# Start-up and layer-entry schedule: input semaphores, release of modulation pairs in the ring, order of first norm, modulation halves and first weight splits

A Trainium2 kernel in raw Bass, reviewed for correctness before it was run.

## The reference

~~~python
import math
import jax, jax.numpy as jnp
from jax import lax
import numpy as np
D_MODEL = 1024
BATCH = 1
SEQ = 256
DEPTH = 2
GRID_W = 64
CTX_LEN = 256
HEAD_DIM = 64
ROPE_THETA = 10000.0
NORM_EPS = 1e-6
NEG_INF = -1e30
A_HEADS = 8
A_KV_HEADS = 2
A_WINDOW = 128
A_BLOCK = 128
B_HEADS = 8
NA_ROWS = 8
NA_COLS = 16
NA_COL_BLOCK = 16
NA_BAND = 32
C_HEADS = 4
C_VDIM = 2 * HEAD_DIM
C_BLOCK = 128
PEER_HEADS = 8
PEER_KEYS = 128
PEER_TOPK = 16
PEER_QDIM = 256
N_EXPERTS = PEER_KEYS * PEER_KEYS
PEER_CHUNK = 128
A_Q_W = A_HEADS * HEAD_DIM
A_KV_W = A_KV_HEADS * HEAD_DIM
B_W = B_HEADS * HEAD_DIM
C_QK_W = C_HEADS * 2 * HEAD_DIM
C_V_W = C_HEADS * C_VDIM
IN_SPLITS = (A_Q_W, A_KV_W, A_KV_W, B_W, B_W, B_W, C_QK_W, C_QK_W, C_V_W, D_MODEL, D_MODEL, D_MODEL)
IN_W = 6912
kernel_name = "hybrid_dit_gqa_natten_diffattn_peer"
def rms_norm(x, g):
    xf = x.astype(jnp.float32)
    y = xf * lax.rsqrt(jnp.mean(xf * xf, axis=-1, keepdims=True) + NORM_EPS)
    return (y * g.astype(jnp.float32)).astype(x.dtype)
def split_cols(p):
    idx = np.cumsum(np.array(IN_SPLITS))[:-1].tolist()
    return jnp.split(p, idx, axis=-1)
def axial_rope(n):
    t = jnp.arange(n, dtype=jnp.int32)
    row = (t // GRID_W).astype(jnp.float32)
    col = (t % GRID_W).astype(jnp.float32)
    n_freq = HEAD_DIM // 4
    inv = ROPE_THETA ** (-jnp.arange(n_freq, dtype=jnp.float32) / n_freq)
    ang = jnp.concatenate([row[:, None] * inv, col[:, None] * inv], axis=-1)
    return jnp.cos(ang), jnp.sin(ang)
def apply_rope(x, cos, sin):
    half = HEAD_DIM // 2
    xf = x.astype(jnp.float32)
    x1, x2 = xf[..., :half], xf[..., half:]
    cs, sn = cos[None, :, None, :], sin[None, :, None, :]
    return jnp.concatenate([x1 * cs - x2 * sn, x2 * cs + x1 * sn], axis=-1).astype(x.dtype)
def project_heads(h, w, rope):
    p = split_cols(h @ w)
    B, n = h.shape[:2]
    aq = p[0].reshape(B, n, A_HEADS, HEAD_DIM)
    ak = p[1].reshape(B, n, A_KV_HEADS, HEAD_DIM)
    av = p[2].reshape(B, n, A_KV_HEADS, HEAD_DIM)
    bq = p[3].reshape(B, n, B_HEADS, HEAD_DIM)
    bk = p[4].reshape(B, n, B_HEADS, HEAD_DIM)
    bv = p[5].reshape(B, n, B_HEADS, HEAD_DIM)
    cq = p[6].reshape(B, n, C_HEADS * 2, HEAD_DIM)
    ck = p[7].reshape(B, n, C_HEADS * 2, HEAD_DIM)
    cv = p[8].reshape(B, n, C_HEADS, C_VDIM)
    if rope is not None:
        cos, sin = rope
        aq, ak = apply_rope(aq, cos, sin), apply_rope(ak, cos, sin)
        cq, ck = apply_rope(cq, cos, sin), apply_rope(ck, cos, sin)
    cq = cq.reshape(B, n, C_HEADS, 2, HEAD_DIM)
    ck = ck.reshape(B, n, C_HEADS, 2, HEAD_DIM)
    return {"aq": aq, "ak": ak, "av": av, "bq": bq, "bk": bk, "bv": bv,
            "cq": cq, "ck": ck, "cv": cv, "ga": p[9], "gb": p[10], "gc": p[11]}
def context_attention(q, k, v, sink=None):
    B, L, H, D = q.shape
    G = k.shape[2]
    R = H // G
    qg = q.reshape(B, L, G, R, D)
    s = jnp.einsum('blgrd,bmgd->bgrlm', qg, k).astype(jnp.float32) * (D ** -0.5)
    if sink is not None:
        sk = jnp.broadcast_to(sink.reshape(G, R, 1, 1).astype(jnp.float32), s.shape[:-1] + (1,))
        s = jnp.concatenate([s, sk], axis=-1)
    p = jax.nn.softmax(s, axis=-1)[..., :L].astype(v.dtype)
    return jnp.einsum('bgrlm,bmgd->blgrd', p, v).reshape(B, L, H * D)
def window_gqa_latent(q, k, v, kc, vc, sink):
    B, N = q.shape[:2]
    L = kc.shape[1]
    nb = N // A_BLOCK
    G, R = A_KV_HEADS, A_HEADS // A_KV_HEADS
    scale = HEAD_DIM ** -0.5
    qb = q.reshape(B, nb, A_BLOCK, G, R, HEAD_DIM)
    def band(t):
        tp = jnp.pad(t, ((0, 0), (A_BLOCK, A_BLOCK), (0, 0), (0, 0))).reshape(B, nb + 2, A_BLOCK, G, HEAD_DIM)
        return jnp.concatenate([tp[:, :-2], tp[:, 1:-1], tp[:, 2:]], axis=2)
    kb, vb = band(k), band(v)
    nk = 3 * A_BLOCK
    qpos = jnp.arange(nb)[:, None] * A_BLOCK + jnp.arange(A_BLOCK)[None, :]
    kpos = jnp.arange(nb)[:, None] * A_BLOCK - A_BLOCK + jnp.arange(nk)[None, :]
    valid = ((jnp.abs(qpos[:, :, None] - kpos[:, None, :]) <= A_WINDOW)
             & (kpos[:, None, :] >= 0) & (kpos[:, None, :] < N))
    s_loc = jnp.einsum('bnqgrd,bnkgd->bgrnqk', qb, kb).astype(jnp.float32) * scale
    s_loc = jnp.where(valid, s_loc, NEG_INF)
    s_ctx = jnp.einsum('bnqgrd,blgd->bgrnql', qb, kc).astype(jnp.float32) * scale
    sk = jnp.broadcast_to(sink.reshape(G, R, 1, 1, 1).astype(jnp.float32), s_loc.shape[:-1] + (1,))
    p = jax.nn.softmax(jnp.concatenate([s_loc, s_ctx, sk], axis=-1), axis=-1).astype(v.dtype)
    o = (jnp.einsum('bgrnqk,bnkgd->bnqgrd', p[..., :nk], vb)
         + jnp.einsum('bgrnql,blgd->bnqgrd', p[..., nk:nk + L], vc))
    return o.reshape(B, N, A_HEADS * HEAD_DIM)
def na_column_tables():
    n_cb = GRID_W // NA_COL_BLOCK
    band0 = np.clip(np.arange(n_cb) * NA_COL_BLOCK - NA_COLS // 2, 0, GRID_W - NA_BAND)
    kcol = band0[:, None] + np.arange(NA_BAND)[None, :]
    qcol = np.arange(n_cb)[:, None] * NA_COL_BLOCK + np.arange(NA_COL_BLOCK)[None, :]
    cstart = np.clip(qcol - NA_COLS // 2, 0, GRID_W - NA_COLS)
    valid = (kcol[:, None, :] >= cstart[:, :, None]) & (kcol[:, None, :] < cstart[:, :, None] + NA_COLS)
    dc = np.clip(kcol[:, None, :] - qcol[:, :, None], -(NA_COLS - 1), NA_COLS - 1) + NA_COLS - 1
    return jnp.asarray(kcol), jnp.asarray(valid), jnp.asarray(dc)
def neighborhood_latent(q, k, v, kc, vc, rpb):
    B, N = q.shape[:2]
    rows = N // GRID_W
    kr = min(NA_ROWS, rows)
    n_cb = GRID_W // NA_COL_BLOCK
    H, D = B_HEADS, HEAD_DIM
    scale = D ** -0.5
    kcol, valid, dc = na_column_tables()
    qg = q.reshape(B, rows, GRID_W, H, D)
    kg = k.reshape(B, rows, GRID_W, H, D)
    vg = v.reshape(B, rows, GRID_W, H, D)
    nloc = kr * NA_BAND
    def row_step(r):
        rs = jnp.clip(r - kr // 2, 0, rows - kr)
        kw = lax.dynamic_slice_in_dim(kg, rs, kr, axis=1)[:, :, kcol]
        vw = lax.dynamic_slice_in_dim(vg, rs, kr, axis=1)[:, :, kcol]
        qr = lax.dynamic_index_in_dim(qg, r, axis=1, keepdims=False).reshape(B, n_cb, NA_COL_BLOCK, H, D)
        s = jnp.einsum('bnqhd,bknjhd->bhnqkj', qr, kw).astype(jnp.float32) * scale
        dr = rs + jnp.arange(kr) - r + NA_ROWS - 1
        bias = rpb[:, dr[None, None, :, None], dc[:, :, None, :]].astype(jnp.float32)
        s = jnp.where(valid[:, :, None, :], s + bias, NEG_INF)
        s_c = jnp.einsum('bnqhd,blhd->bhnql', qr, kc).astype(jnp.float32) * scale
        logits = jnp.concatenate([s.reshape(B, H, n_cb, NA_COL_BLOCK, nloc), s_c], axis=-1)
        p = jax.nn.softmax(logits, axis=-1).astype(v.dtype)
        p_loc = p[..., :nloc].reshape(B, H, n_cb, NA_COL_BLOCK, kr, NA_BAND)
        o = (jnp.einsum('bhnqkj,bknjhd->bnqhd', p_loc, vw)
             + jnp.einsum('bhnql,blhd->bnqhd', p[..., nloc:], vc))
        return o.reshape(B, GRID_W, H * D)
    o = lax.map(row_step, jnp.arange(rows, dtype=jnp.int32))
    return jnp.moveaxis(o, 0, 1).reshape(B, N, H * D)
def diff_lambda(lam, lam_init):
    lf = lam.astype(jnp.float32)
    return jnp.exp(jnp.sum(lf[0] * lf[1])) - jnp.exp(jnp.sum(lf[2] * lf[3])) + lam_init
def diff_attention_block(qb, k, v, lam):
    s = jnp.einsum('bqhmd,bkhmd->bhmqk', qb, k).astype(jnp.float32) * (HEAD_DIM ** -0.5)
    p = jax.nn.softmax(s, axis=-1)
    a = (p[:, :, 0] - lam * p[:, :, 1]).astype(v.dtype)
    return jnp.einsum('bhqk,bkhd->bqhd', a, v)
def diff_attention_latent(q, k, v, kc, vc, lam):
    B, N = q.shape[:2]
    nb = N // C_BLOCK
    kall = jnp.concatenate([k, kc], axis=1)
    vall = jnp.concatenate([v, vc], axis=1)
    qb = jnp.moveaxis(q.reshape(B, nb, C_BLOCK, C_HEADS, 2, HEAD_DIM), 1, 0)
    o = lax.map(lambda t: diff_attention_block(t, kall, vall, lam), qb)
    return jnp.moveaxis(o, 0, 1).reshape(B, N, C_HEADS, C_VDIM)
def diff_head_norm(o, g, lam_init):
    B, n = o.shape[:2]
    y = rms_norm(o, g.reshape(C_HEADS, C_VDIM)) * (1.0 - lam_init)
    return y.reshape(B, n, C_V_W)
def merge_branches(hd, ya, yb, yc, wa, wb, wc, wo):
    m = (jax.nn.sigmoid(hd["ga"]) * (ya @ wa) + jax.nn.sigmoid(hd["gb"]) * (yb @ wb)
         + jax.nn.sigmoid(hd["gc"]) * (yc @ wc))
    return m @ wo
def peer_ffn(h, wq, keys, u, v):
    shp = h.shape
    t = h.reshape(-1, PEER_CHUNK, shp[-1])
    def chunk(tc):
        q = (tc @ wq).reshape(PEER_CHUNK, PEER_HEADS, 2, PEER_QDIM // 2)
        s = jnp.einsum('thpd,hpkd->thpk', q, keys).astype(jnp.float32)
        sv, si = lax.top_k(s, PEER_TOPK)
        cand_s = (sv[:, :, 0, :, None] + sv[:, :, 1, None, :]).reshape(PEER_CHUNK, PEER_HEADS, PEER_TOPK * PEER_TOPK)
        cand_i = (si[:, :, 0, :, None] * PEER_KEYS + si[:, :, 1, None, :]).reshape(PEER_CHUNK, PEER_HEADS, PEER_TOPK * PEER_TOPK)
        top_s, pos = lax.top_k(cand_s, PEER_TOPK)
        e = jnp.take_along_axis(cand_i, pos, axis=-1)
        g = jax.nn.softmax(top_s, axis=-1)
        act = jax.nn.gelu(jnp.einsum('thkd,td->thk', u[e], tc).astype(jnp.float32), approximate=False)
        return jnp.einsum('thk,thkd->td', (g * act).astype(tc.dtype), v[e])
    return lax.map(chunk, t).reshape(shp)
def setup_inputs(seed: int = 0) -> dict:
    key = jax.random.key(seed)
    ks = jax.random.split(key, 24)
    D = D_MODEL
    def nrm(k, shape, s):
        return jax.random.normal(k, shape, jnp.float32) * s
    return {
        "x": nrm(ks[0], (BATCH, SEQ, D), 1.0),
        "c": nrm(ks[1], (BATCH, D), 1.0),
        "ctx": nrm(ks[2], (BATCH, CTX_LEN, D), 1.0),
        "c_ctx": nrm(ks[3], (D,), 1.0),
        "w_mod": nrm(ks[4], (DEPTH, D, 6 * D), 0.5 * D ** -0.5),
        "b_mod": nrm(ks[5], (DEPTH, 6 * D), 0.01),
        "g_norm1": 1.0 + nrm(ks[6], (DEPTH, D), 0.05),
        "g_norm2": 1.0 + nrm(ks[7], (DEPTH, D), 0.05),
        "w_in": nrm(ks[8], (DEPTH, D, IN_W), D ** -0.5),
        "a_sink": nrm(ks[9], (DEPTH, A_HEADS), 0.5),
        "b_rpb": nrm(ks[10], (DEPTH, B_HEADS, 2 * NA_ROWS - 1, 2 * NA_COLS - 1), 0.1),
        "c_lambda": nrm(ks[11], (DEPTH, 4, HEAD_DIM), 0.1),
        "c_subln": 1.0 + nrm(ks[12], (DEPTH, C_V_W), 0.05),
        "w_branch_a": nrm(ks[13], (DEPTH, A_Q_W, D), A_Q_W ** -0.5),
        "w_branch_b": nrm(ks[14], (DEPTH, B_W, D), B_W ** -0.5),
        "w_branch_c": nrm(ks[15], (DEPTH, C_V_W, D), C_V_W ** -0.5),
        "w_out": nrm(ks[16], (DEPTH, D, D), D ** -0.5),
        "peer_wq": nrm(ks[17], (DEPTH, D, PEER_HEADS * PEER_QDIM), D ** -0.5),
        "peer_keys": nrm(ks[18], (DEPTH, PEER_HEADS, 2, PEER_KEYS, PEER_QDIM // 2), (PEER_QDIM // 2) ** -0.5),
        "peer_u": nrm(ks[19], (DEPTH, N_EXPERTS, D), D ** -0.5),
        "peer_v": nrm(ks[20], (DEPTH, N_EXPERTS, D), PEER_HEADS ** -0.5),
        "g_final": 1.0 + nrm(ks[21], (D,), 0.05),
    }
def reference(x, c, ctx, c_ctx, w_mod, b_mod, g_norm1, g_norm2, w_in, a_sink, b_rpb, c_lambda,
              c_subln, w_branch_a, w_branch_b, w_branch_c, w_out, peer_wq, peer_keys, peer_u,
              peer_v, g_final):
    N = x.shape[1]
    rope = axial_rope(N)
    xc = ctx
    for l in range(DEPTH):
        last = l == DEPTH - 1
        lam_init = 0.8 - 0.6 * math.exp(-0.3 * l)
        lam = diff_lambda(c_lambda[l], lam_init)
        mod = (jax.nn.silu(c) @ w_mod[l] + b_mod[l])[:, None, :]
        mod_c = jax.nn.silu(c_ctx) @ w_mod[l] + b_mod[l]
        sh1, sc1, gt1, sh2, sc2, gt2 = jnp.split(mod, 6, axis=-1)
        sh1c, sc1c, gt1c, sh2c, sc2c, gt2c = jnp.split(mod_c, 6, axis=-1)
        h = rms_norm(x, g_norm1[l]) * (1.0 + sc1) + sh1
        hc = rms_norm(xc, g_norm1[l]) * (1.0 + sc1c) + sh1c
        lat = project_heads(h, w_in[l], rope)
        con = project_heads(hc, w_in[l], None)
        ya = window_gqa_latent(lat["aq"], lat["ak"], lat["av"], con["ak"], con["av"], a_sink[l])
        yb = neighborhood_latent(lat["bq"], lat["bk"], lat["bv"], con["bk"], con["bv"], b_rpb[l])
        yc = diff_head_norm(diff_attention_latent(lat["cq"], lat["ck"], lat["cv"], con["ck"], con["cv"], lam),
                            c_subln[l], lam_init)
        x = x + gt1 * merge_branches(lat, ya, yb, yc, w_branch_a[l], w_branch_b[l], w_branch_c[l], w_out[l])
        h2 = rms_norm(x, g_norm2[l]) * (1.0 + sc2) + sh2
        x = x + gt2 * peer_ffn(h2, peer_wq[l], peer_keys[l], peer_u[l], peer_v[l])
        if not last:
            ya_c = context_attention(con["aq"], con["ak"], con["av"], a_sink[l])
            yb_c = context_attention(con["bq"], con["bk"], con["bv"])
            yc_c = diff_head_norm(diff_attention_block(con["cq"], con["ck"], con["cv"], lam), c_subln[l], lam_init)
            xc = xc + gt1c * merge_branches(con, ya_c, yb_c, yc_c, w_branch_a[l], w_branch_b[l], w_branch_c[l], w_out[l])
            h2c = rms_norm(xc, g_norm2[l]) * (1.0 + sc2c) + sh2c
            xc = xc + gt2c * peer_ffn(h2c, peer_wq[l], peer_keys[l], peer_u[l], peer_v[l])
    return rms_norm(x, g_final)
_drawn_inputs = setup_inputs
def setup_inputs(seed=0):
    import zlib
    import numpy as np
    out = dict(_drawn_inputs(seed))
    spreads = {}
    factors = {'b_mod': 3.599,
     'g_norm1': 3.926,
     'g_norm2': 2.738,
     'a_sink': 8.0,
     'b_rpb': 8.0,
     'c_lambda': 3.005,
     'c_subln': 4.996}
    for name, (base, spread) in spreads.items():
        noise = np.random.default_rng([zlib.crc32(name.encode()), seed]).standard_normal(out[name].shape)
        drawn = base * np.exp(spread * noise) if base else spread * noise
        out[name] = __import__('jax').numpy.asarray(drawn.astype(out[name].dtype))
    for name, factor in factors.items():
        out[name] = (out[name] * factor).astype(out[name].dtype)
    return out
~~~

## The kernel before

This version passed the check below.

Parts that the change does not touch are left out, as marked.

~~~python
import math
from contextlib import ExitStack
import numpy as np
import concourse.bass as bass
from concourse import mybir
P = 128
D = 1024
DC = D // P
N_LAT = 256
N_CTX = 256
T = N_LAT + N_CTX
TT = T // P
DEPTH = 2
GRID_W = 64
HD = 64
KEYS = 128
PH = 8
TOPK = 16
HK = PH * TOPK
EPS = 1e-6
NEG = -1e30
USED = -3.0e38
LAM_INIT = [0.8 - 0.6 * math.exp(-0.3 * l) for l in range(DEPTH)]
RING = 4
BLOCKS = 16
PAIR = BLOCKS * P
MOD_UNITS = 6 * DC
MOD_PAIRS = MOD_UNITS // 2
QKV_PAIRS = 15
MERGE_PAIRS = 18
WOUT_PAIRS = 4
WQ_PAIRS = 8
HALVES = 2
ROWS = KEYS // HALVES
HOT = 4
GROUPS = N_LAT // 8
MOD_GROUPS = 6 * D // 512
UNITS = ([("aq", u) for u in range(4)] + [("ak", 0)] + [("bq", u) for u in range(4)] + [("bk", u) for u in range(4)]
         + [("cq", u) for u in range(4)] + [("ck", u) for u in range(4)])
NU = len(UNITS)
ROPED = [k for k, (name, _) in enumerate(UNITS) if name[0] != "b"]
UNIT_AT = {unit: k for k, unit in enumerate(UNITS)}
STREAMS = [[0, 1], [0]]
PASSES = [(0, 1), (0, 0), (1, 0)]
STEPS = [[(l, s, u, qt) for s in STREAMS[l] for u in range(12) for qt in range(2)] for l in range(DEPTH)]
STEP0 = [0, len(STEPS[0])]
BIASED = {}
# ... lines 48 to 51 left out
RUNS, QKV_AT, MERGE_AT, WOUT_AT, WQ_AT, UV_AT = [], [], [], [], [], []
MOD_AT = [[], []]
KEYS_DRAM = []
def _number():
    at, dram = 0, 0
    def run(count, kind, l=0, again=None):
        nonlocal at, dram
        RUNS.append((at, count, kind, l, dram if again is None else again))
# ... lines 60 to 82 left out
TOTAL_PAIRS, DRAM_PAIRS = _number()
def kind_of(p):
    return [kind for at, count, kind, _, _ in RUNS if at <= p < at + count][0]
def through(p):
    return sum(kind_of(q) == kind_of(p) for q in range(p + 1))
DENSE = [p for p in range(TOTAL_PAIRS) if kind_of(p) == "dense"]
def dense(p):
    return DENSE.index(p)
MERGE_BLOCK = [0]
for _i in range(6 * DC):
    MERGE_BLOCK.append(MERGE_BLOCK[-1] + (DC if _i % 2 == 0 else 4))
MERGE_ENDS = [[j for j in range(MERGE_PAIRS) if MERGE_BLOCK[i] < BLOCKS * (j + 1) <= MERGE_BLOCK[i + 1]]
              for i in range(6 * DC)]
C_G1, C_G2, C_BMOD, C_SUBLN = 0, DC, 2 * DC, 2 * DC + MOD_UNITS
C_LAYER = C_SUBLN + 4
C_GF = DEPTH * C_LAYER
C_COND = C_GF + DC
C_SINK = C_COND + 2 * DC
C_ALL = C_SINK + DEPTH * 8
K_IDENT, K_ONES, K_IOTA, K_ROT, K_ZERO, K_MASK, K_ALL = 0, 128, 256, 384, 512, 640, 1152
def build(nc, x_in, small_in, lambda_in, const_in_dram, rope_in, bias_in, stream_in, experts_in, out):
# ... lines 104 to 106 left out
    ALU = mybir.AluOpType
    ACT = mybir.ActivationFunctionType
    AX = mybir.AxisListType
    ctx = ExitStack()
    with ctx:
        def sb(name, shape, dt=fp32):
            return ctx.enter_context(nc.sbuf_tensor(name, shape, dt))
        def sem(name):
            return ctx.enter_context(nc.semaphore(name))
# ... lines 116 to 125 left out
        ps = ctx.enter_context(nc.psum_tensor("ps", [P, 8, 512], fp32))
# ... lines 127 to 138 left out
        with nc.sbuf_tensor("att", [P, 30720], fp32) as big:
            pass
        with nc.sbuf_tensor("ys_hi", [P, 12, T], fp32r) as ys_hi, \
                nc.sbuf_tensor("ys_lo", [P, 12, T], fp32r) as ys_lo, \
                nc.sbuf_tensor("h1_hi", [P, DC, T], fp32r) as h1_hi, \
                nc.sbuf_tensor("h1_lo", [P, DC, T], fp32r) as h1_lo, \
                nc.sbuf_tensor("m_hi", [P, DC, T], fp32r) as m_hi, \
                nc.sbuf_tensor("m_lo", [P, DC, T], fp32r) as m_lo:
# ... lines 147 to 168 left out
        o += 2048
        rstd = big[:, o:o + 512]
        chunk = big[:, o + 512:o + 1536].rearrange("p (b t) -> p b t", b=2)
        sig = big[:, o:o + 2048].rearrange("p (b t) -> p b t", b=4)
        big = sb("gate_region", [P, ROWS * N_LAT])
        pickt = sb("pickt", [P, 3, N_LAT])
        hots = sb("hots", [P, HOT * 8 * (ROWS + KEYS)])
        h_hi = sb("h_hi", [P, DC, N_LAT], fp32r)
        h_lo = sb("h_lo", [P, DC, N_LAT], fp32r)
        w_hi = sb("w_hi", [P, 2, N_LAT], fp32r)
        w_lo = sb("w_lo", [P, 2, N_LAT], fp32r)
# ... lines 180 to 193 left out
        places = big[:, o + 3200:o + 3456]
        hot = big[:, o + 3456:o + 5504].rearrange("p (h k i) -> p h k i", h=PH, k=TOPK)
        ex = big[:, o + 5504:o + 5632].rearrange("p (h k) -> p h k", h=PH)
        exs = big[:, o + 5632:o + 5648]
        picks = big[:, o + 5648:o + 6416].rearrange("p (b w k) -> p b w k", b=2, w=3)
        keys = big[:, 12 * D:14 * D]
        hot_i = hots[:, 0:HOT * 8 * ROWS].rearrange("p (b q i) -> p b q i", b=HOT, q=8)
        hot_j = hots[:, HOT * 8 * ROWS:].rearrange("p (b q j) -> p b q j", b=HOT, q=8)
        wfull = wfull_region[:, :].rearrange("p (b t) -> p b t", b=2)
        mod_rows = hots[0:2, 0:6 * D // 2]
        accs = hots[:, 0:2048].rearrange("p (b d) -> p b d", b=2)
        arrived = [sem(f"arrived{i}") for i in range(RING)]
        released = sem("released")
        inputs_in = sem("inputs_in")
        bias_arrived = [sem(f"bias_arrived{i}") for i in range(2)]
        cond_ready = sem("cond_ready")
        mod_group_done = sem("mod_group_done")
        mod_row_copied = sem("mod_row_copied")
        mod_cols_done = sem("mod_cols_done")
        mod_cols_copied = sem("mod_cols_copied")
        mod_ready = sem("mod_ready")
        lam_dots = sem("lam_dots")
        lam_exps = sem("lam_exps")
        sq_ready = sem("sq_ready")
        inverse_ready = sem("inverse_ready")
        root_ready = sem("root_ready")
        sq_summed = sem("sq_summed")
        scaled = sem("scaled")
        shifted = sem("shifted")
# ... lines 223 to 286 left out
        def wait_pair(eng, p, i=0):
            eng.wait_ge(arrived[p % RING], i * 16 + 16 * (p // RING + 1))
        def block_of(p, b):
            q = p + b // BLOCKS
            return ring[:, q % RING, (b % BLOCKS) * P:(b % BLOCKS + 1) * P]
        def root_at(n=None, l=None, h=None):
            return (0, 5, 6, 7, 12, 13)[n] if n is not None else (1, 8)[l] + h
        def used(d):
            p = DENSE[d]
            for l in range(DEPTH):
                j = p - QKV_AT[l]
                if 0 <= j < 10:
                    return proj_done, l * NU + 2 * j + 2
# ... lines 300 to 310 left out
                if 0 <= j < WOUT_PAIRS:
                    return wout_done, DC * l + 2 * j + 2
            r = [r for r in range(3) if 0 <= p - WQ_AT[r] < WQ_PAIRS][0]
            return pq_done, 16 * r + 2 * (p - WQ_AT[r]) + 2
        def dense_slot(p, b):
            d = dense(p + b // BLOCKS)
            cols = slice((b % BLOCKS) * P, (b % BLOCKS + 1) * P)
            return wt_hi[:, d % 2, cols], wt_lo[:, d % 2, cols]
        def event(n, again=False):
            return (0, 2, 3, 4, 6)[n] + again
        def norm_x(n):
            return [(0, 0, T), (8, N_LAT, T), (16, 0, N_LAT), (24, 0, T), (32, 0, N_LAT), (40, 0, N_LAT)][n]
        block = ctx.enter_context(nc.Block())
        @block.sync
        def _(sp):
            sp.dma_start(small[:, :], small_in).then_inc(inputs_in, 16)
            sp.dma_start(lambdas_sb, lambda_in).then_inc(inputs_in, 16)
            def load(p, src, i=0):
                if p >= RING:
                    held = p - RING
                    read = {"raw": released, "dense": dense_lo_ready, "experts": v_lo_ready}[kind_of(held)]
                    sp.wait_ge(read, i * RING + through(held))
                sp.dma_start(ring[:, p % RING, :], src).then_inc(arrived[p % RING], 16)
            for p, count, kind, l, first in RUNS:
                def src(k):
                    return experts_in[l, k, :, :] if kind == "experts" else stream_in[first + k, :, :]
                for k in range(min(count, RING)):
                    load(p + k, src(k))
                rounds = count // RING
                if rounds > 1:
                    with sp.Fori(0, rounds - 1) as i:
                        for k in range(RING):
                            load(p + RING + k, src(i * RING + RING + k), i)
                for k in range(max(rounds, 1) * RING, count):
                    load(p + k, src(k))
            sp.wait_ge(out_ready, 1)
            sp.dma_start(out, final).then_inc(out_stored, 16)
            sp.wait_ge(out_stored, 16)
        @block.tensor
        def _(pe):
            mm = nc.tensor.matmul
            def mm3(dst, a, b, start, stop):
                mm(dst, a[0], b[0], start=start, stop=False)
                mm(dst, a[0], b[1], start=False, stop=False)
                return mm(dst, a[1], b[0], start=False, stop=stop)
            def wait_dense(p):
                pe.wait_ge(dense_lo_ready, dense(p) + 1)
            def mod(l, half, banks):
                p0 = MOD_AT[l][half]
                done = (2 * l + half) * (MOD_GROUPS // 2)
                for g in range(MOD_GROUPS // 2):
                    if g >= 2:
                        pe.wait_ge(mod_row_copied, done + g - 1)
                    for c in range(DC):
                        q = p0 + 2 * g + c // 4
                        if c % 4 == 0:
                            wait_pair(pe, q)
                        last = mm(ps[0:2, banks[g % 2], :], cond[:, c, :],
                                  ring[:, q % RING, (c % 4) * 512:(c % 4 + 1) * 512],
                                  start=(c == 0), stop=(c == DC - 1))
                        if c == 3:
                            last.then_inc(released, 1)
                    last.then_inc(mod_group_done, 1)
                    pe.wait_ge(mod_group_done, done + g + 1)
                    pe.sem_inc(released, 1)
                pe.wait_ge(mod_row_copied, done + MOD_GROUPS // 2)
                for u in range(MOD_UNITS // 2):
                    last = nc.tensor.transpose(ps[:, banks[0], 2 * u:2 * u + 2], mod_rows[:, u * P:(u + 1) * P],
                                               ident[0:2, 0:2])
                last.then_inc(mod_cols_done, 1)
            def sums(n):
                _, c0, c1 = norm_x(n)
                for c in range(DC):
                    m = n * DC + c
                    pe.wait_ge(sq_ready, m + 1)
                    mm(ps[:, 0, 0:c1 - c0], ones, sq[:, c % 2, 0:c1 - c0], start=(c == 0), stop=(c == DC - 1))\
                        .then_inc(sq_summed, 1)
            def proj(l):
                p0 = QKV_AT[l]
                def rotate(r):
                    k = ROPED[r]
# ... lines 392 to 397 left out
                def h1(c, cols):
                    return first_hi[:, c, cols], first_lo[:, c, cols]
                turn = 0
                for k, (name, u) in enumerate(UNITS):
# ... lines 402 to 406 left out
                    for c in range(DC):
                        if k == 0:
                            pe.wait_ge(h_ready, event((0, 3)[l]) * DC + c + 1)
                        last = mm3(ps[:, k % 4, 0:n], dense_slot(p0, k * DC + c), h1(c, slice(0, n)),
                                   c == 0, c == DC - 1)
# ... lines 412 to 509 left out
            def merge(l):
                n = T if len(STREAMS[l]) == 2 else N_LAT
                p0 = MERGE_AT[l]
                for item in range(6 * DC):
                    branch = item % 6 // 2
                    bank = item % 8
                    if 4 <= item < 8:
                        pe.wait_ge(inverse_ready, root_at(l=l, h=item - 4) + 1)
                    if item >= 8:
                        pe.wait_ge(prod_done, 3 * DC * l + (item - 8) // 2 + 1)
# ... lines 520 to 522 left out
                    for c in range(count):
# ... lines 524 to 526 left out
                        if item == 0:
                            pe.wait_ge(h_ready, event((0, 3)[l], True) * DC + c + 1)
                        if item % 2 == 0:
                            src = h1_hi[:, c, 0:n], h1_lo[:, c, 0:n]
# ... lines 531 to 556 left out
            def peer(r):
                p0 = WQ_AT[r]
                for u in range(16):
# ... lines 560 to 563 left out
                    for c in range(DC):
                        if u == 0:
                            pe.wait_ge(h_ready, event((1, 2, 4)[r]) * DC + c + 1)
                        last = mm3(ps[:, u % 2, 0:N_LAT], dense_slot(p0, u * DC + c), (h_hi[:, c, :], h_lo[:, c, :]),
                                   c == 0, c == DC - 1)
# ... lines 569 to 583 left out
                for half in range(HALVES):
# ... lines 585 to 601 left out
                    def expert_scores(i, k):
                        pe.wait_ge(u_lo_ready, i * 4 + (n0 + k + 1))
                        if not isinstance(i, int) or n0 + k >= 4:
                            pe.wait_ge(w_full_ready, i * 4 + (n0 + k - 3))
                        for c in range(DC):
                            cols = slice(c * P, (c + 1) * P)
                            last = mm3(ps[:, k, 0:N_LAT], (u_hi[:, k % 2, cols], u_lo[:, k % 2, cols]),
                                       (h_hi[:, c, :], h_lo[:, c, :]), c == 0, c == DC - 1)
                        last.then_inc(s_done, 1)
                    def expert_values(i, k):
                        pe.wait_ge(v_lo_ready, i * 4 + (n0 + k + 1))
                        pe.wait_ge(w_ready, i * 4 + (n0 + k + 1))
                        for tt in range(2):
                            toks = slice(tt * P, (tt + 1) * P)
                            for w, v in ((w_hi, v_hi), (w_hi, v_lo), (w_lo, v_hi)):
                                for d in range(2):
                                    last = mm(ps[:, 4 + 2 * tt + d, :], w[:, k % 2, toks],
                                              v[:, k % 2, 512 * d:512 * (d + 1)], start=False, stop=False)
                        last.then_inc(values_done, 1)
                    expert_scores(0, 0)
# ... lines 622 to 631 left out
                    expert_values(ROWS // 4 - 1, 3)
                for b in range(4):
                    last = mm(ps[:, 4 + b, :], zero, finite, start=False, stop=True)
                last.then_inc(acc_done, 1)
                for c in range(DC):
                    if c == 0:
                        pe.wait_ge(acc_copied, 4 * (r + 1))
                    for tt in range(2):
                        o = (c % 2) * 256 + tt * P
                        last = nc.tensor.transpose(ps[:, c // 2, o:o + P], accs[:, tt, c * P:(c + 1) * P], ident)
                    if c % 2 == 1:
                        last.then_inc(outt_done, 1)
            pe.wait_ge(inputs_in, 64)
            pe.wait_ge(cond_ready, 1)
            n = 0
            for l in range(DEPTH):
                sums((0, 3)[l])
                if l == 0:
                    mod(0, 0, (6, 7))
                    pe.wait_ge(mod_cols_copied, 1)
                    mod(0, 1, (6, 7))
                proj(l)
                attention(l)
                head_norm(l)
                merge(l)
                w_out(l)
                for r, (pl, s) in enumerate(PASSES):
                    if pl == l:
                        sums((1, 2, 4)[r])
                        peer(r)
            sums(5)
        @block.scalar
        def _(act):
            act.dma_start(const[:, :], const_in_dram).then_inc(inputs_in, 16)
            act.dma_start(x[:, :, :], x_in).then_inc(inputs_in, 16)
            order = [0]
            def link(ins):
                order[0] += 1
                ins.then_inc(act_order, 1)
                act.wait_ge(act_order, order[0])
            def root(at, w, buf=rstd):
                act.wait_ge(inverse_ready, at + 1)
                nc.scalar.activation(buf[:, 0:w], buf[:, 0:w], ACT.Sqrt).then_inc(root_ready, 1)
            def split(d, first=False):
                if not first:
                    act.wait_ge(*used(d - 2))
                wait_pair(act, DENSE[d])
                nc.scalar.activation(wt_hi[:, d % 2, :], ring[:, DENSE[d] % RING, :], ACT.Copy)\
                    .then_inc(dense_hi_ready, 1)
            def squares(n):
# ... lines 682 to 684 left out
                for c in range(DC):
                    m = n * DC + c
                    if m >= 2:
                        act.wait_ge(sq_summed, m - 1)
                    nc.scalar.activation(sq[:, c % 2, 0:c1 - c0], x[:, c, c0:c1], ACT.Square).then_inc(sq_ready, 1)
                if n:
                    root(root_at(n), c1 - c0)
            def mod_half(l, half, banks, between=None):
                done = (2 * l + half) * (MOD_GROUPS // 2)
                for g in range(MOD_GROUPS // 2):
                    act.wait_ge(mod_group_done, done + g + 1)
                    if g == 0 and done:
                        act.wait_ge(mod_cols_done, 2 * l + half)
                    nc.scalar.activation(mod_rows[:, g * 512:(g + 1) * 512], ps[0:2, banks[g % 2], :], ACT.Copy)\
# ... lines 699 to 705 left out
                nc.scalar.activation(mod_raw[:, first:first + MOD_UNITS // 2, :],
                                     ps[:, banks[0], 0:MOD_UNITS].rearrange("p (u s) -> p u s", s=2),
                                     ACT.Copy).then_inc(mod_cols_copied, 1)
            def shifts(e, l, kind, streams, dst):
                w = len(streams) * N_LAT
                for c in range(DC):
                    m = e * DC + c
                    act.wait_ge(scaled, m + 1)
                    for at, s in enumerate(streams):
                        o = chunk[:, c % 2, at * N_LAT:(at + 1) * N_LAT]
                        shift = modc[:, kind * DC + c, s:s + 1]
                        nc.scalar.activation(dst[:, c, at * N_LAT:(at + 1) * N_LAT], o, ACT.Identity, bias=shift)
                        last = nc.scalar.activation(o, o, ACT.Identity, bias=shift)
                    last.then_inc(shifted, 1)
            act.wait_ge(inputs_in, 64)
            nc.scalar.activation(cond[:, :, :], small[:, C_COND:C_COND + 2 * DC].rearrange("p (c s) -> p c s", s=2),
                                 ACT.Silu).then_inc(cond_ready, 1)
            act.wait_ge(lam_dots, 1)
            nc.scalar.activation(lam[:, 4:8], lam[:, 0:4], ACT.Exp).then_inc(lam_exps, 1)
            for l in range(DEPTH):
                streams = STREAMS[l]
                n = T if len(streams) == 2 else N_LAT
                squares((0, 3)[l])
                if l == 0:
                    mod_half(0, 0, (6, 7))
                    mod_half(0, 1, (6, 7))
                    root(root_at(0), T)
                split(dense(QKV_AT[l]), True)
                split(dense(QKV_AT[l]) + 1, True)
                shifts(event((0, 3)[l]), l, 0, [0, 1], first_hi)
                for k, (name, u) in enumerate(UNITS):
                    w = N_LAT if (l == DEPTH - 1 and name[1] == "q") else T
                    act.wait_ge(proj_done, l * NU + k + 1)
                    nc.scalar.activation(feat[:, k, 0:w], ps[:, k % 4, 0:w], ACT.Copy,
                                         scale=HD ** -0.5 if name[1] == "q" else 1.0).then_inc(proj_copied, 1)
                    if k % 2 == 1:
                        split(dense(QKV_AT[l]) + k // 2 + 2)
                for j in range(12, QKV_PAIRS + 2):
                    split(dense(QKV_AT[l]) + j)
                steps = STEPS[l]
                def exps(i):
                    _, s, u, qt = steps[i]
# ... lines 748 to 775 left out
                for h in range(4):
                    nc.scalar.activation(head_sq[:, h, 0:n], yt[:, 8 + h, 0:n], ACT.Square).then_inc(cn_sq, 1)
                shifts(event((0, 3)[l], True), l, 0, streams, h1_hi)
                for u in range(12):
                    if u >= 8:
                        act.wait_ge(cn_ready, 4 * l + u - 7)
                    elif u == 4:
                        for h in range(4):
                            root(root_at(l=l, h=h), n, head_rstd[:, h, :])
                    nc.scalar.activation(ys_hi[:, u, 0:n], yt[:, u, 0:n], ACT.Copy).then_inc(y_hi_ready, 1)
                def m_high(j):
                    act.wait_ge(added, 2 * (DC * l + j + 1))
                    nc.scalar.activation(m_hi[:, j, 0:n], sig[:, (3 * j + 2) % 4, 0:n], ACT.Copy).then_inc(m_hi_ready, 1)
                act.wait_ge(h_ready, event((0, 3)[l], True) * DC + DC)
                for item in range(6 * DC):
                    if item % 2 == 0:
# ... lines 792 to 801 left out
                    for j in MERGE_ENDS[item]:
                        split(dense(MERGE_AT[l]) + j + 2)
                    if item % 6 == 2 and item > 6:
                        m_high(item // 6 - 1)
                m_high(DC - 1)
                for j in range(WOUT_PAIRS):
                    split(dense(WOUT_AT[l]) + j + 2)
                for r, (pl, s) in enumerate(PASSES):
                    if pl != l:
                        continue
                    squares((1, 2, 4)[r])
                    if r == 1:
                        split(dense(WQ_AT[r]), True)
                        split(dense(WQ_AT[r]) + 1, True)
                    shifts(event((1, 2, 4)[r]), l, 3, [s], h_hi)
                    for u in range(16):
                        act.wait_ge(pq_done, 16 * r + u + 1)
                        nc.scalar.activation(pq[:, u, :], ps[:, u % 2, 0:N_LAT], ACT.Copy).then_inc(pq_copied, 1)
                        if u % 2 == 1 and u // 2 + 2 < WQ_PAIRS:
                            split(dense(WQ_AT[r]) + u // 2 + 2)
                    def split_u(i, m):
                        wait_pair(act, UV_AT[r] + m, i)
                        if not isinstance(i, int) or i * 4 + r * KEYS + m >= 2:
                            act.wait_ge(s_done, i * 4 + (r * KEYS + m - 1))
                        nc.scalar.activation(u_hi[:, m % 2, :], ring[:, (UV_AT[r] + m) % RING, 0:D], ACT.Copy)\
                            .then_inc(u_hi_ready, 1)
                    def split_v(i, m):
                        if not isinstance(i, int) or i * 4 + r * KEYS + m >= 2:
                            act.wait_ge(values_done, i * 4 + (r * KEYS + m - 1))
                        nc.scalar.activation(v_hi[:, m % 2, :], ring[:, (UV_AT[r] + m) % RING, D:2 * D], ACT.Copy)\
                            .then_inc(v_hi_ready, 1)
                    def pick_exps(tt):
                        act.wait_ge(topd_ready, 2 * r + tt + 1)
                        nc.scalar.activation(ex, tv, ACT.Exp).then_inc(topexp_ready, 1)
                    if r < 2:
                        mod_half(1, r, (0, 1), lambda: pick_exps(0))
                    split_u(0, 0)
                    split_u(0, 1)
# ... lines 840 to 913 left out
        def _(dve):
            v = nc.vector
            order = [0]
            def link(ins):
                order[0] += 1
                ins.then_inc(dve_order, 1)
                dve.wait_ge(dve_order, order[0])
            def inverse(src, dst, count):
                link(v.tensor_scalar(dst, src, 1.0 / count, EPS, ALU.mult, ALU.add))
                v.reciprocal(dst, dst).then_inc(inverse_ready, 1)
            def inverse_root(at, src, dst, count):
                inverse(src, dst, count)
                dve.wait_ge(root_ready, at + 1)
            def split(d):
                dve.wait_ge(dense_hi_ready, d + 1)
                v.tensor_tensor(wt_lo[:, d % 2, :], ring[:, DENSE[d] % RING, :], wt_hi[:, d % 2, :], ALU.subtract)\
                    .then_inc(dense_lo_ready, 1)
            def norm(n, gain, streams, dst, again=False, pairs=()):
                need, c0, c1 = norm_x(n)
                e = event(n, again)
                if not again:
                    dve.wait_ge(sq_summed, (n + 1) * DC)
                    inverse(ps[:, 0, 0:c1 - c0], rstd[:, 0:c1 - c0], D)
                    for d in pairs:
                        split(d)
                    dve.wait_ge(root_ready, root_at(n) + 1)
                def low(c):
                    dve.wait_ge(shifted, e * DC + c + 1)
                    w = len(streams) * N_LAT
                    v.tensor_tensor(dst[1][:, c, 0:w], chunk[:, c % 2, 0:w], dst[0][:, c, 0:w], ALU.subtract)\
                        .then_inc(h_ready, 1)
                for c in range(DC):
                    if c >= 2:
                        low(c - 2)
                        dve.wait_ge(h_ready, e * DC + c - 1)
                    for at, s in enumerate(streams):
                        cols = slice(at * N_LAT, (at + 1) * N_LAT)
                        last = v.scalar_tensor_tensor(chunk[:, c % 2, cols], x[:, c, c0 + at * N_LAT:c0 + (at + 1) * N_LAT],
                                                      gain[:, c, s:s + 1], rstd[:, cols], ALU.mult, ALU.mult)
                    last.then_inc(scaled, 1)
                low(DC - 2)
                low(DC - 1)
            def lambdas():
                for l in range(DEPTH):
                    for d in range(2):
                        o = 2 * d * HD
                        last = v.tensor_tensor_reduce(out=rstd[:, o + l * HD:o + (l + 1) * HD], in0=lambdas_sb[:, l, o:o + HD],
                                                      in1=lambdas_sb[:, l, o + HD:o + 2 * HD], scale=1.0, scalar=0.0,
                                                      op0=ALU.mult, op1=ALU.add,
                                                      accum_out=lam[:, 2 * l + d:2 * l + d + 1])
                last.then_inc(lam_dots, 1)
                dve.wait_ge(lam_exps, 1)
                for l in range(DEPTH):
                    minus = lam[:, 8 + l:9 + l]
                    link(v.tensor_tensor(minus, lam[:, 5 + 2 * l:6 + 2 * l], lam[:, 4 + 2 * l:5 + 2 * l], ALU.subtract))
                    link(v.tensor_scalar(minus, minus, -LAM_INIT[l], None, ALU.add))
            def modulation(l):
                base = l * C_LAYER
# ... lines 972 to 974 left out
                link(v.tensor_tensor(modc[:, :, :], mod_raw[:, :, :],
                                     small[:, base + C_BMOD:base + C_BMOD + MOD_UNITS].unsqueeze(2)
                                     .to_broadcast([P, MOD_UNITS, 2]), ALU.add))
                for kind, gcol, dst in ((1, C_G1, a1), (4, C_G2, a2)):
                    last = v.scalar_tensor_tensor(dst[:, :, :], modc[:, kind * DC:(kind + 1) * DC, :], 1.0,
                                                  small[:, base + gcol:base + gcol + DC].unsqueeze(2)
                                                  .to_broadcast([P, DC, 2]), ALU.add, ALU.mult)
                last.then_inc(mod_ready, 1)
                dve.wait_ge(mod_ready, l + 1)
            def rope(l):
                dve.wait_ge(rope_in_sem, 16 * (l + 1))
                def turn(k):
# ... lines 987 to 992 left out
                    v.tensor_tensor(f, f, t, ALU.add).then_inc(roped, 1)
                d0 = dense(QKV_AT[l])
                for k in range(NU):
                    if k - 1 in ROPED:
# ... lines 997 to 1003 left out
                for w, dst in enumerate((vb, vc)):
                    split(d0 + 13 + 2 * w)
                    for t in range(TT):
                        dve.wait_ge(v_done, 9 * l + 2 + 4 * w + t)
                        v.tensor_copy(dst[:, t, :], ps[:, 4 * w + t, :]).then_inc(v_copied, 1)
                    split(d0 + 14 + 2 * w)
            def attention(l):
                steps = STEPS[l]
                sinks = small[:, C_SINK + 8 * l:C_SINK + 8 * (l + 1)]
                def maxima(i):
# ... lines 1014 to 1028 left out
                    if u < 4:
                        link(v.tensor_tensor(st[:, 0:2], st[:, 0:2], sinks[:, 2 * u:2 * u + 2], ALU.max))
                        v.tensor_tensor(st[:, 10:12], sinks[:, 2 * u:2 * u + 2], st[:, 0:2], ALU.subtract)
                    v.tensor_scalar(st[:, 2:4], st[:, 0:2], -1.0, None, ALU.mult).then_inc(max_ready, 1)
                def normalise(i):
                    _, s, u, qt = steps[i]
# ... lines 1035 to 1042 left out
                    if u < 8:
                        v.tensor_scalar(p0, p0, st[:, 8:9], None, ALU.mult)
                        v.tensor_scalar(p1, p1, st[:, 9:10], None, ALU.mult).then_inc(prob_ready, 1)
                    else:
                        link(v.tensor_scalar(p1, p1, st[:, 9:10], lam[:, 8 + l:9 + l], ALU.mult, ALU.mult))
# ... lines 1048 to 1063 left out
            def head_norm(l):
# ... lines 1065 to 1075 left out
                for h in range(4):
                    dve.wait_ge(root_ready, root_at(l=l, h=h) + 1)
                    link(v.scalar_tensor_tensor(yt[:, 8 + h, 0:n], yt[:, 8 + h, 0:n],
                                                small[:, l * C_LAYER + C_SUBLN + h:l * C_LAYER + C_SUBLN + h + 1],
# ... lines 1080 to 1181 left out
            def peer(r, l, s):
# ... lines 1183 to 1193 left out
                def split_v(i, m):
                    dve.wait_ge(v_hi_ready, i * 4 + (r * KEYS + m + 1))
                    v.tensor_tensor(v_lo[:, m % 2, :], ring[:, (UV_AT[r] + m) % RING, D:2 * D], v_hi[:, m % 2, :],
                                    ALU.subtract).then_inc(v_lo_ready, 1)
                for tt in range(2):
                    picks_of(r, tt)
# ... lines 1200 to 1203 left out
                for half in range(HALVES):
# ... lines 1205 to 1224 left out
                    def tile(i, k, left=KEYS):
                        n = n0 + k
                        dve.wait_ge(gelu_done, i * 4 + (n + 1))
                        v.tensor_tensor(wfull[:, k % 2, :], ps[:, k, 0:N_LAT], gates[:, i * 4 + k, :], ALU.mult)\
                            .then_inc(w_full_ready, 1)
                        if not isinstance(i, int) or i * 4 + n >= 2:
                            dve.wait_ge(values_done, i * 4 + (n - 1))
                        dve.wait_ge(w_full_ready, i * 4 + (n + 1))
# ... lines 1233 to 1244 left out
                        for k in range(4):
                            tile(i, k)
                    for k in range(4):
                        tile(ROWS // 4 - 1, k, 4 - k if half == HALVES - 1 else KEYS)
                        if half == 0:
                            rows(0, k, g0 + GROUPS, half + 1)
                for c in range(DC):
                    dve.wait_ge(outt_done, DC // 2 * r + c // 2 + 1)
                    o = (c % 2) * 256
                    cols = slice(s * N_LAT, (s + 1) * N_LAT)
                    v.scalar_tensor_tensor(x[:, c, cols], ps[:, c // 2, o:o + N_LAT], modc[:, 5 * DC + c, s:s + 1],
                                           x[:, c, cols], ALU.mult, ALU.add).then_inc(x_ready, 1)
            dve.wait_ge(inputs_in, 64)
            lambdas()
            for l in range(DEPTH):
                modulation(l)
                d = dense(QKV_AT[l])
                norm((0, 3)[l], a1, [0, 1], (first_hi, first_lo), pairs=(d, d + 1))
                rope(l)
                attention(l)
                head_norm(l)
                merge(l)
                for r, (pl, s) in enumerate(PASSES):
                    if pl == l:
                        d = dense(WQ_AT[r])
                        norm((1, 2, 4)[r], a2, [s], (h_hi, h_lo), pairs=(d, d + 1) if r == 1 else ())
                        peer(r, l, s)
            dve.wait_ge(sq_summed, 6 * DC)
            inverse_root(root_at(5), ps[:, 0, 0:N_LAT], rstd[:, 0:N_LAT], D)
            for c in range(DC):
                last = v.scalar_tensor_tensor(final[:, c, :], x[:, c, 0:N_LAT], small[:, C_GF + c:C_GF + c + 1],
                                              rstd[:, 0:N_LAT], ALU.mult, ALU.mult)
            last.then_inc(out_ready, 1)
IN_SPLITS = (512, 128, 128, 512, 512, 512, 512, 512, 512, 1024, 1024, 1024)
def blocks(w):
    return w.reshape(-1, P, P).transpose(1, 0, 2)
def head_order():
    return np.concatenate([np.arange(h * HD, (h + 1) * HD) for u in range(4) for h in (u, u + 4)])
def wide(w):
    n = w.shape[1] // 512
    return w.reshape(DC, P, n, 4, P).transpose(1, 2, 0, 3, 4).reshape(P, n * DC * 4, P)
def pairs(parts):
    whole = np.concatenate(parts, axis=1)
    return whole.reshape(P, -1, BLOCKS * P).transpose(1, 0, 2)
def weight_stream(w_in, wa, wb, wc, w_out, wq, keys):
# ... lines 1290 to 1304 left out
    out.append(keys.reshape(16, KEYS, P).transpose(2, 0, 1))
    return pairs(out)
def expert_pairs(u, v):
    ut = u.reshape(DEPTH, KEYS, KEYS, DC, P).transpose(0, 1, 4, 3, 2).reshape(DEPTH, KEYS, P, D)
# ... lines 1309 to 1344 left out
def kernel(**inputs):
# ... lines 1346 to 1373 left out
    args = [nc.dram_tensor(name, m.shape, mybir.dt.from_np(m.dtype), kind="ExternalInput").ap()
            for name, m in arrays.items()]
    out = nc.dram_tensor("out", (P, DC, N_LAT), mybir.dt.float32, kind="ExternalOutput").ap()
# ... lines 1377 to 1381 left out
~~~

## The change

The change shortens the start of the kernel and the entry to each layer. The small input gets its own semaphore, so `cond` and the first modulation half can run while `x` and the constants are still loading. Ring slots that hold modulation weights are freed by two counters that matmuls raise directly, in place of a PE self-wait and a sequencer increment. The first norm's sums, inverse and root move between the two modulation halves, and the second weight split of a projection moves behind the norm.

~~~diff
--- before.py
+++ after.py
@@ -202,9 +202,10 @@
         wfull = wfull_region[:, :].rearrange("p (b t) -> p b t", b=2)
         mod_rows = hots[0:2, 0:6 * D // 2]
         accs = hots[:, 0:2048].rearrange("p (b d) -> p b d", b=2)
         arrived = [sem(f"arrived{i}") for i in range(RING)]
-        released = sem("released")
+        mod_pair_used = sem("mod_pair_used")
+        small_in_sem = sem("small_in_sem")
         inputs_in = sem("inputs_in")
         bias_arrived = [sem(f"bias_arrived{i}") for i in range(2)]
         cond_ready = sem("cond_ready")
         mod_group_done = sem("mod_group_done")
@@ -322,15 +323,18 @@
             return [(0, 0, T), (8, N_LAT, T), (16, 0, N_LAT), (24, 0, T), (32, 0, N_LAT), (40, 0, N_LAT)][n]
         block = ctx.enter_context(nc.Block())
         @block.sync
         def _(sp):
-            sp.dma_start(small[:, :], small_in).then_inc(inputs_in, 16)
+            sp.dma_start(small[:, :], small_in).then_inc(small_in_sem, 16)
             sp.dma_start(lambdas_sb, lambda_in).then_inc(inputs_in, 16)
             def load(p, src, i=0):
                 if p >= RING:
                     held = p - RING
-                    read = {"raw": released, "dense": dense_lo_ready, "experts": v_lo_ready}[kind_of(held)]
-                    sp.wait_ge(read, i * RING + through(held))
+                    n, kind = through(held), kind_of(held)
+                    if kind == "raw":
+                        sp.wait_ge(mod_pair_used if n % 2 else mod_group_done, i * (RING // 2) + (n + 1) // 2)
+                    else:
+                        sp.wait_ge(dense_lo_ready if kind == "dense" else v_lo_ready, i * RING + n)
                 sp.dma_start(ring[:, p % RING, :], src).then_inc(arrived[p % RING], 16)
             for p, count, kind, l, first in RUNS:
                 def src(k):
                     return experts_in[l, k, :, :] if kind == "experts" else stream_in[first + k, :, :]
@@ -368,13 +372,12 @@
                         last = mm(ps[0:2, banks[g % 2], :], cond[:, c, :],
                                   ring[:, q % RING, (c % 4) * 512:(c % 4 + 1) * 512],
                                   start=(c == 0), stop=(c == DC - 1))
                         if c == 3:
-                            last.then_inc(released, 1)
+                            last.then_inc(mod_pair_used, 1)
                     last.then_inc(mod_group_done, 1)
-                    pe.wait_ge(mod_group_done, done + g + 1)
-                    pe.sem_inc(released, 1)
                 pe.wait_ge(mod_row_copied, done + MOD_GROUPS // 2)
+                pe.wait_ge(inputs_in, 48)
                 for u in range(MOD_UNITS // 2):
                     last = nc.tensor.transpose(ps[:, banks[0], 2 * u:2 * u + 2], mod_rows[:, u * P:(u + 1) * P],
                                                ident[0:2, 0:2])
                 last.then_inc(mod_cols_done, 1)
@@ -640,15 +643,14 @@
                         o = (c % 2) * 256 + tt * P
                         last = nc.tensor.transpose(ps[:, c // 2, o:o + P], accs[:, tt, c * P:(c + 1) * P], ident)
                     if c % 2 == 1:
                         last.then_inc(outt_done, 1)
-            pe.wait_ge(inputs_in, 64)
             pe.wait_ge(cond_ready, 1)
-            n = 0
             for l in range(DEPTH):
+                if l == 0:
+                    mod(0, 0, (6, 7))
                 sums((0, 3)[l])
                 if l == 0:
-                    mod(0, 0, (6, 7))
                     pe.wait_ge(mod_cols_copied, 1)
                     mod(0, 1, (6, 7))
                 proj(l)
                 attention(l)
@@ -716,24 +718,26 @@
                         shift = modc[:, kind * DC + c, s:s + 1]
                         nc.scalar.activation(dst[:, c, at * N_LAT:(at + 1) * N_LAT], o, ACT.Identity, bias=shift)
                         last = nc.scalar.activation(o, o, ACT.Identity, bias=shift)
                     last.then_inc(shifted, 1)
-            act.wait_ge(inputs_in, 64)
+            act.wait_ge(small_in_sem, 16)
             nc.scalar.activation(cond[:, :, :], small[:, C_COND:C_COND + 2 * DC].rearrange("p (c s) -> p c s", s=2),
                                  ACT.Silu).then_inc(cond_ready, 1)
             act.wait_ge(lam_dots, 1)
             nc.scalar.activation(lam[:, 4:8], lam[:, 0:4], ACT.Exp).then_inc(lam_exps, 1)
             for l in range(DEPTH):
                 streams = STREAMS[l]
                 n = T if len(streams) == 2 else N_LAT
+                if l == 0:
+                    mod_half(0, 0, (6, 7))
+                    act.wait_ge(inputs_in, 48)
                 squares((0, 3)[l])
                 if l == 0:
-                    mod_half(0, 0, (6, 7))
+                    root(root_at(0), T)
                     mod_half(0, 1, (6, 7))
-                    root(root_at(0), T)
                 split(dense(QKV_AT[l]), True)
+                shifts(event((0, 3)[l]), l, 0, [0, 1], first_hi)
                 split(dense(QKV_AT[l]) + 1, True)
-                shifts(event((0, 3)[l]), l, 0, [0, 1], first_hi)
                 for k, (name, u) in enumerate(UNITS):
                     w = N_LAT if (l == DEPTH - 1 and name[1] == "q") else T
                     act.wait_ge(proj_done, l * NU + k + 1)
                     nc.scalar.activation(feat[:, k, 0:w], ps[:, k % 4, 0:w], ACT.Copy,
@@ -811,10 +815,11 @@
                         continue
                     squares((1, 2, 4)[r])
                     if r == 1:
                         split(dense(WQ_AT[r]), True)
+                    shifts(event((1, 2, 4)[r]), l, 3, [s], h_hi)
+                    if r == 1:
                         split(dense(WQ_AT[r]) + 1, True)
-                    shifts(event((1, 2, 4)[r]), l, 3, [s], h_hi)
                     for u in range(16):
                         act.wait_ge(pq_done, 16 * r + u + 1)
                         nc.scalar.activation(pq[:, u, :], ps[:, u % 2, 0:N_LAT], ACT.Copy).then_inc(pq_copied, 1)
                         if u % 2 == 1 and u // 2 + 2 < WQ_PAIRS:
@@ -927,16 +932,17 @@
             def split(d):
                 dve.wait_ge(dense_hi_ready, d + 1)
                 v.tensor_tensor(wt_lo[:, d % 2, :], ring[:, DENSE[d] % RING, :], wt_hi[:, d % 2, :], ALU.subtract)\
                     .then_inc(dense_lo_ready, 1)
-            def norm(n, gain, streams, dst, again=False, pairs=()):
+            def norm(n, gain, streams, dst, again=False, rooted=False, pair=None):
                 need, c0, c1 = norm_x(n)
                 e = event(n, again)
-                if not again:
+                if not (again or rooted):
                     dve.wait_ge(sq_summed, (n + 1) * DC)
                     inverse(ps[:, 0, 0:c1 - c0], rstd[:, 0:c1 - c0], D)
-                    for d in pairs:
-                        split(d)
+                if pair is not None:
+                    split(pair)
+                if not again:
                     dve.wait_ge(root_ready, root_at(n) + 1)
                 def low(c):
                     dve.wait_ge(shifted, e * DC + c + 1)
                     w = len(streams) * N_LAT
@@ -952,8 +958,10 @@
                                                       gain[:, c, s:s + 1], rstd[:, cols], ALU.mult, ALU.mult)
                     last.then_inc(scaled, 1)
                 low(DC - 2)
                 low(DC - 1)
+                if pair is not None:
+                    split(pair + 1)
             def lambdas():
                 for l in range(DEPTH):
                     for d in range(2):
                         o = 2 * d * HD
@@ -1253,22 +1261,23 @@
                     o = (c % 2) * 256
                     cols = slice(s * N_LAT, (s + 1) * N_LAT)
                     v.scalar_tensor_tensor(x[:, c, cols], ps[:, c // 2, o:o + N_LAT], modc[:, 5 * DC + c, s:s + 1],
                                            x[:, c, cols], ALU.mult, ALU.add).then_inc(x_ready, 1)
-            dve.wait_ge(inputs_in, 64)
+            dve.wait_ge(small_in_sem, 16)
+            dve.wait_ge(inputs_in, 48)
             lambdas()
+            dve.wait_ge(sq_summed, DC)
+            inverse(ps[:, 0, :], rstd, D)
             for l in range(DEPTH):
                 modulation(l)
-                d = dense(QKV_AT[l])
-                norm((0, 3)[l], a1, [0, 1], (first_hi, first_lo), pairs=(d, d + 1))
+                norm((0, 3)[l], a1, [0, 1], (first_hi, first_lo), rooted=(l == 0), pair=dense(QKV_AT[l]))
                 rope(l)
                 attention(l)
                 head_norm(l)
                 merge(l)
                 for r, (pl, s) in enumerate(PASSES):
                     if pl == l:
-                        d = dense(WQ_AT[r])
-                        norm((1, 2, 4)[r], a2, [s], (h_hi, h_lo), pairs=(d, d + 1) if r == 1 else ())
+                        norm((1, 2, 4)[r], a2, [s], (h_hi, h_lo), pair=dense(WQ_AT[r]) if r == 1 else None)
                         peer(r, l, s)
             dve.wait_ge(sq_summed, 6 * DC)
             inverse_root(root_at(5), ps[:, 0, 0:N_LAT], rstd[:, 0:N_LAT], D)
             for c in range(DC):
~~~

## The check

The check is the build for the chip, then a run in the instruction-level simulator with its race detector on. The run must end, and the outputs must be finite and agree with the reference within bounds. The ways it can end:

A. it passes
B. a data race: two accesses to the same memory (SBUF, PSUM or DRAM) that nothing orders, a PSUM bank conflict among them
C. a semaphore race: a wait that different increments can meet, or an increment or clear that is not ordered with a wait and can change what the wait sees
D. deadlock or hang: instructions wait on each other for ever, whether the build finds the cycle, the simulator stops, or the run times out
E. NaN or inf turns up in an output or on the way
F. wrong values: finite, but they differ from the reference by more than the check allows
G. a read of memory that was never written or still holds another tile's data, or an access out of bounds
H. the build refuses the kernel: no space, an operand or instruction that the hardware rules do not allow, or a check of the builder such as low-precision accumulation
I. the chip stops the program with an error

## The review, before the run

**Ring release, modulation pairs.** A half has 6 groups of two pairs, 12 pairs. The matmul at `c == 3` raises `mod_pair_used`, and the group's last matmul raises `mod_group_done`. SP picks by parity of `n = through(held)` and waits for `(n + 1) // 2`. Each raw run starts after a multiple of 12 pairs, so odd `n` is always a group's first pair. In the Fori each trip advances four pairs, two groups, which matches `i * (RING // 2)`. Example: pair 33 needs `mod_pair_used` at 17; `mod(1, 0)` starts from 12 and its group 4 gives 17. Both counters only rise, from one engine in order. The inner `kind` is local to `load`, so `src` still sees the run's kind.

**Dropped PE self-wait.** Group g still waits `mod_row_copied` at `done + g - 1` before reusing its bank. The transposes wait for all six row copies.

**Input semaphores.** `inputs_in` now counts lambdas, const and x, 48 in all, and every visible wait uses the full 48. ACT reads `small` after `small_in_sem`, and DVE waits for both. PE needs only `cond` and the ring until the transposes, which sit behind `pe.wait_ge(inputs_in, 48)`; `ones` in `sums` comes later still. ACT waits 48 before `squares(0)` reads `x`.

**Start-up cycle check.**
- ACT: cond, `lam_dots`, exp, `mod_half(0, 0)`, squares, root, `mod_half(0, 1)`.
- PE: `mod(0, 0)`, sums, `mod_cols_copied` 1, `mod(0, 1)`.
- DVE: lambdas, `sq_summed` 8, inverse, modulation.

The first modulation half needs DVE only for `lam_dots`. Root needs the inverse, which needs the sums, which need the squares. No cycle appears.

**PSUM.** Sums use bank 0 and the modulation uses banks 6 and 7. DVE may read bank 0 during `mod(0, 1)`, but in different banks. `proj` first writes bank 0 after `h_ready`, which DVE raises after the inverse. `mod(0, 1)` restarts banks 6 and 7 only after `mod_cols_copied`.

**`rstd` lives longer.** It must now survive `mod_half(0, 1)`, which writes `mod_rows` in `hots`. `sig` coexists with ys, h1 and m, 28672 words, inside a 30720-word region, which puts `rstd` at word 28672. If the three allocations share a base, `hots` starts near word 17152 and `mod_rows` ends near 20224, so they do not overlap. Lambda scratch in `rstd` is finished before the inverse, through `lam_exps` and the links. `sq` is fully consumed before ACT passes the root.

**Root numbering.** The hoisted inverse is still the first `inverse_ready`. `rooted=(l == 0)` skips the second inverse but keeps the root wait. Norms with `again` skip both, as before.

**Moved second split.** ACT does split d, shifts, split d+1; DVE does split d, norm, split d+1, so both counters keep order. PE's first two units use only pair d. The unguarded `True` slots are safe: for pass 1 and layer 1, ACT has already waited for `acc_done` of the earlier pass. The new `pair` argument reaches only the norms that had `pairs`.

**Numerics, shapes.** The arithmetic is the same, and `ps[:, 0, :]` into `rstd` is 512 by 512. The removed `n = 0` is not needed by any visible function.

**Least trust.** The omitted stretch at the end of the scalar block and before the vector block may hold another queue's program. An old wait of 64 on `inputs_in` there would hang, and a transfer that took `root_ready` or `cond_ready` as a sign of later work would race. All four original increments and three waits are visible and were changed together, so this is only a residual risk.

A 80%, B 6%, C 2%, D 6%, E 1%, F 2%, G 1%, H 2%, I 0%.

Forecast: A.

## The result

The version passed the check.

## Why

The pass shows that the run ended, that the race detector raised nothing, and that the outputs agree with the reference. The explanation below is read from the code. Every counterfactual is not run.

**Order of the start.** PE runs `mod(0, 0, (6, 7))`, then `sums(0)`, then `mod(0, 1, (6, 7))`. ACT runs `mod_half(0, 0, (6, 7))`, then `squares(0)` and `root(root_at(0), T)`, then `mod_half(0, 1, (6, 7))`. The two orders agree.

Suppose PE had kept `sums` in front of `mod(0, 0)`, with ACT's `squares` behind `mod_half(0, 0)`. PE would wait for `sq_ready`, ACT would wait for `mod_group_done`, and each would hold what the other needs.

**The hoisted inverse.** ACT's root now stands before `mod_half(0, 1)` and waits for `inverse_ready` 1. DVE supplies it with `inverse(ps[:, 0, :], rstd, D)`, placed before `modulation(l)`.

Had the inverse stayed in `norm`, it would stand behind `modulation(0)`, which reads all of `mod_raw`. ACT's root would hold up the second half's copies, and DVE would sit behind them.

**Root numbers.** `rooted=(l == 0)` leaves out the second inverse but keeps `dve.wait_ge(root_ready, root_at(n) + 1)`. Without that skip, `inverse_ready` would run one ahead of `root_at`. Later roots could then start before their own inverse, and the first root's result would be overwritten.

**Ring slots.** A half has 6 groups of two pairs. Raw pair `n`, counted from 1, is a group's first pair when odd, and `mod_pair_used` reaches `(n + 1) // 2` once it is read. When even, it is the last pair, and `mod_group_done` reaches `n // 2`.

A Fori trip moves four pairs, hence two groups, which is `i * (RING // 2)`. Leaving `i * RING` there would, from the second trip on, ask for a count that needs the very pair still to be loaded, or a later one, so it would never arrive. Both signals sit on matmuls, so neither the sequencer's `sem_inc` nor the self-wait in front of it is needed any longer.

**Banks 6 and 7.** `mod(0, 1)` skips the row wait for its first two groups. Bank 6 is guarded by `pe.wait_ge(mod_cols_copied, 1)`. Bank 7 is guarded by the wait for all six row copies before the transposes. `mod_rows` is guarded by ACT's wait on `mod_cols_done` at group 0.

**Inputs.** `small` has its own semaphore, and in the code shown the other three transfers are waited for only as the full 48. DVE raises `lam_dots` only after `dve.wait_ge(inputs_in, 48)`, and ACT waits for `lam_dots` before its first row copy. PE's transposes follow those copies. So the new waits of 48 on ACT and PE repeat an order that already exists at start-up.

**Second split.** ACT splits d, does the shifts, then splits d + 1. DVE splits d, does the norm, then splits d + 1. The counters rise in the same order on both engines, and the first two projection units read only pair d.

**Not settled.** `rstd` now has to survive the second modulation half. No visible write in that span names it, but some allocations are left out, so its exact distance from other buffers is not shown. Nor is any gain in time.

## On a chip

The DMA page says that an intermediate count on a semaphore shared by several transfers does not tell which bytes have landed; the code shown waits only for the full 48, so that sharing is sound by that rule. The PSUM page says accesses by two engines to different banks run clean, which covers DVE reading bank 0 while PE writes banks 6 and 7. Nothing shown runs this version on a chip or gives its time there.

## The review in hindsight

The forecast was right. Two steps decided it. One was the count of raw pairs against the two counters, with the example of pair 33 and count 17. The other was laying the three engines' start-up orders side by side, which is where a cycle would have shown.

The sentence "The first modulation half needs DVE only for `lam_dots`" is true, but the review does not follow `lam_dots` back. DVE raises it only after `dve.wait_ge(inputs_in, 48)`, so ACT's first row copy already waits for all four of these input transfers. The stated intent, that the first modulation half can run while `x` and the constants load, holds only for `cond` and for PE's first two groups: PE's third group waits for a row copy. The new waits on ACT and PE thus add no order there. This does not touch the forecast.

The `rstd` placement was rightly marked as resting on a shared base. The pass shows no harm in the run but does not confirm those addresses.

## What to carry to other kernels

When work is reordered across engines, write each engine's new sequence side by side and check that every producer stands before its waiter. Here ACT's root moved ahead of the second modulation half, and DVE's inverse had to move ahead of `modulation` with it. When one release counter is split in two, recount the parity, the start of each run and the factor per loop trip. When several transfers in flight together share a semaphore, wait only for their full sum, and give a separate one to any transfer that is needed early.
